# A change to a kernel

A Trainium2 kernel in Tile. Each change is traced through the code before it is run; then its result is given, and at the end why.

## The inputs

From the reference program:

~~~python
D_MODEL = 1024
BATCH = 1
SEQ = 512
DEPTH = 2
N_A_LAYERS = DEPTH // 2
N_B_LAYERS = DEPTH - N_A_LAYERS
GDN_HEADS = D_MODEL // 128
GDN_DK = 128
GDN_DV = 128
CONV_K = 4
CHUNK = 64
GDN_HK = GDN_HEADS * GDN_DK
GDN_HV = GDN_HEADS * GDN_DV
GDN_IN = 2 * GDN_HK + 2 * GDN_HV + 2 * GDN_HEADS
DIFF_HEADS = D_MODEL // 256
DIFF_DH = 128
DIFF_QW = DIFF_HEADS * 2 * DIFF_DH
DIFF_VW = DIFF_HEADS * 2 * DIFF_DH
ROT_DIM = DIFF_DH // 4
ROPE_THETA = 500000.0
Q_BLOCK = 128
D_FF = 4 * D_MODEL
EPS = 1e-6
kernel_name = "yoco_gdn_diffattn_adaln_trunk"
_drawn_inputs = setup_inputs
def setup_inputs(seed: int = 0) -> dict:
    key = jax.random.key(seed)
    ks = jax.random.split(key, 32)
    D = D_MODEL
    def nrm(k, shape, scale):
        return jax.random.normal(k, shape, jnp.float32) * scale
    dt = jnp.exp(jax.random.uniform(ks[8], (N_A_LAYERS, GDN_HEADS), jnp.float32) * (math.log(0.1) - math.log(0.001)) + math.log(0.001))
    return {
        "x": nrm(ks[0], (BATCH, SEQ, D), 1.0),
        "c": nrm(ks[1], (BATCH, D), 1.0),
        "mod_w": nrm(ks[2], (DEPTH, D, 6 * D), 0.5 * D ** -0.5),
        "mod_b": nrm(ks[3], (DEPTH, 6 * D), 0.02),
        "norm_mix_g": 1.0 + nrm(ks[4], (DEPTH, D), 0.02),
        "norm_mlp_g": 1.0 + nrm(ks[5], (DEPTH, D), 0.02),
        "a_w_in": nrm(ks[6], (N_A_LAYERS, D, GDN_IN), D ** -0.5),
        "a_conv_w": nrm(ks[7], (N_A_LAYERS, CONV_K, 2 * GDN_HK + GDN_HV), CONV_K ** -0.5),
        "a_log": jnp.log(jax.random.uniform(ks[9], (N_A_LAYERS, GDN_HEADS), jnp.float32, 1.0, 16.0)),
        "a_dt_bias": dt + jnp.log(-jnp.expm1(-dt)),
        "a_out_norm_g": 1.0 + nrm(ks[10], (N_A_LAYERS, GDN_DV), 0.02),
        "a_w_out": nrm(ks[11], (N_A_LAYERS, GDN_HV, D), GDN_HV ** -0.5),
        "kv_mod_w": nrm(ks[12], (D, 2 * D), 0.5 * D ** -0.5),
        "kv_mod_b": nrm(ks[13], (2 * D,), 0.02),
        "kv_norm_g": 1.0 + nrm(ks[14], (D,), 0.02),
        "kv_w": nrm(ks[15], (D, DIFF_HEADS * 2 * DIFF_DH + DIFF_VW), D ** -0.5),
        "b_w_q": nrm(ks[16], (N_B_LAYERS, D, DIFF_QW), D ** -0.5),
        "b_lambda": nrm(ks[17], (N_B_LAYERS, 4, DIFF_DH), 0.1),
        "b_subln_g": 1.0 + nrm(ks[18], (N_B_LAYERS, 2 * DIFF_DH), 0.02),
        "b_w_out": nrm(ks[19], (N_B_LAYERS, DIFF_VW, D), DIFF_VW ** -0.5),
        "mlp_w1": nrm(ks[20], (DEPTH, D, D_FF), D ** -0.5),
        "mlp_w2": nrm(ks[21], (DEPTH, D_FF, D), D_FF ** -0.5),
        "final_g": 1.0 + nrm(ks[22], (D,), 0.02),
    }
def setup_inputs(seed=0):
    import zlib
    import numpy as np
    out = dict(_drawn_inputs(seed))
    spreads = {}
    factors = {'norm_mix_g': 7.625,
     'norm_mlp_g': 4.502,
     'a_out_norm_g': 8.0,
     'kv_mod_b': 7.272,
     'kv_norm_g': 27.911,
     'b_subln_g': 64.0,
     'final_g': 8.111}
    for name, (base, spread) in spreads.items():
        noise = np.random.default_rng([zlib.crc32(name.encode()), seed]).standard_normal(out[name].shape)
        drawn = base * np.exp(spread * noise) if base else spread * noise
        out[name] = __import__('jax').numpy.asarray(drawn.astype(out[name].dtype))
    for name, factor in factors.items():
        out[name] = (out[name] * factor).astype(out[name].dtype)
    return out
~~~

## The kernel

This version passes the check below.

~~~python
import math
from contextlib import ExitStack
import numpy as np
import concourse.bass as bass
import concourse.tile as tile
from concourse import mybir
from concourse._compat import with_exitstack
F32 = mybir.dt.float32
F32R = mybir.dt.float32r
AF = mybir.ActivationFunctionType
ALU = mybir.AluOpType
AX = mybir.AxisListType
PSUM = bass.MemoryType.PSUM
P = 128
D = 1024
KT = D // P
S = 512
NT = S // P
H = 8
DFF = 4096
EPS = 1e-6
ROT = 32
LAM_INIT = 0.8 - 0.6 * math.exp(-0.3)
NEG = -1.0e30
SUB = 16
C_MODB = 0
C_KVMODB = C_MODB + 96
C_GMIX = C_KVMODB + 16
C_GMLP = C_GMIX + 16
C_GKV = C_GMLP + 16
C_GFIN = C_GKV + 8
C_CONV = C_GFIN + 8
C_OUTG = C_CONV + 96
C_SUBG = C_OUTG + 1
C_LAM = C_SUBG + 2
N_COLS = C_LAM + 4
M_ID = 0
M_LE = 128
M_GT = 256
M_L1 = 384
M_LV = 512
M_CAUSAL = M_LV + 128
N_MASK = M_CAUSAL + 128
def host_masks():
    i = np.arange(P)
    m = np.zeros((P, N_MASK), np.float32)
    m[:, M_ID:M_ID + P] = np.eye(P)
    m[:, M_LE:M_LE + P] = i[:, None] <= i[None, :]
    m[:, M_GT:M_GT + P] = i[:, None] > i[None, :]
    m[:, M_L1:M_L1 + P] = (i[:, None] // SUB) == (i[None, :] // SUB)
    same = (i[:, None] // (2 * SUB)) == (i[None, :] // (2 * SUB))
    low = (i[:, None] // SUB % 2 == 1) & (i[None, :] // SUB % 2 == 0)
    m[:, M_LV:M_LV + P] = same & low
    m[:, M_CAUSAL:M_CAUSAL + P] = np.where(i[None, :] <= i[:, None], 0.0, NEG)
    return m
def host_rope():
    pos = np.arange(S, dtype=np.float32)
    e = (-np.arange(0, ROT, 2, dtype=np.float32) / np.float32(ROT)).astype(np.float64)
    inv = (500000.0 ** e).astype(np.float32)
    fr = (pos[:, None] * inv[None, :]).astype(np.float32).astype(np.float64)
    c, s = np.cos(fr).T, np.sin(fr).T
    return np.stack([np.concatenate([c, c]), np.concatenate([-s, s])]).astype(np.float32)
@with_exitstack
def trunk_kernel(ctx: ExitStack, tc: tile.TileContext, a, outT, dbg=None):
    nc = tc.nc
    V, G, A, T = nc.vector, nc.gpsimd, nc.scalar, nc.tensor
    count = [0]
    def nm(s):
        count[0] += 1
        return f"{s}_{count[0]}"
    def open_pool(name, side="left", bufs=1):
        st = ExitStack()
        p = st.enter_context(tc.tile_pool(name=nm(name), bufs=bufs, side=side, reuse_waits="tile"))
        return p, st
    cp = ctx.enter_context(tc.tile_pool(name="cp", bufs=1))
    wp = ctx.enter_context(tc.tile_pool(name="wp", bufs=4))
    tp = ctx.enter_context(tc.tile_pool(name="tp", bufs=6))
    hp = ctx.enter_context(tc.tile_pool(name="hp", bufs=16))
    xp = ctx.enter_context(tc.tile_pool(name="xp", bufs=KT))
    np_ = ctx.enter_context(tc.tile_pool(name="np", bufs=2))
    dp = ctx.enter_context(tc.tile_pool(name="dp", bufs=3, space=bass.MemoryType.DRAM))
    c_pool, c_st = open_pool("cs", "right")
    pools = {}
    ps_stack = [None]
    def psum_split(**tags):
        if ps_stack[0] is not None:
            ps_stack[0].close()
        st = ps_stack[0] = ExitStack()
        pools["p"] = st.enter_context(tc.tile_pool(name=nm("ps"), space=PSUM, reuse_waits="tile", bufs=1))
        pools["n"] = tags
    def big(pool, tag, bufs, dt=F32):
        return pool.tile([P, S], dt, tag=tag, name=nm(tag), bufs=bufs)
    def col(n, name="c"):
        return tp.tile([P, n], F32, tag=f"{name}{n}", name=nm(name))
    def bank(tag):
        return pools["p"].tile([P, S], F32, tag=tag, name=nm("p" + tag), bufs=pools["n"][tag])
    def dump(name, ap):
        if dbg is not None and name in dbg:
            nc.sync.dma_start(dbg[name], ap)
    def bc(ap, n):
        return ap.unsqueeze(2).to_broadcast([ap.shape[0], ap.shape[1], n])
    def v3(ap, n=P):
        return ap.rearrange("p (u f) -> p u f", f=n)
    psum_split(j=3, a=2, i=2, r=1)
    xs = [None] * KT
    x_in = a["xT"].rearrange("(k p) s -> p k s", p=P)
    def load_x():
        t = []
        for k in range(KT):
            xt = big(xp, "x", KT)
            nc.sync.dma_start(xt, x_in[:, k])
            t.append(xt)
        return t
    xs = load_x()
    cs = c_pool.tile([P, D], F32, name="cs")
    crow = cs[0:1, :]
    nc.scalar.dma_start(crow, a["c"])
    cols = cp.tile([P, N_COLS], F32, name="cols")
    nc.scalar.dma_start(cols, a["cols"])
    mask = cp.tile([P, N_MASK], F32, name="mask")
    nc.sync.dma_start(mask, a["masks"])
    rows = cp.tile([P, 16], F32, name="rows")
    nc.scalar.dma_start(rows[:, 0:8], a["a_log"].partition_broadcast(P).rearrange("p a b -> p (a b)"))
    nc.scalar.dma_start(rows[:, 8:16], a["a_dt_bias"].partition_broadcast(P).rearrange("p a b -> p (a b)"))
    ones = cp.tile([P, P], F32, name="ones")
    V.memset(ones, 1.0)
    for n in range(2):
        pcs = bank("a")
        T.matmul(pcs, lhsT=ones[0:1, :], rhs=crow[:, n * S:(n + 1) * S], start=True, stop=True)
        A.activation(cs[:, n * S:(n + 1) * S], pcs, AF.Silu)
    ident = mask[:, M_ID:M_ID + P]
    m_le = mask[:, M_LE:M_LE + P]
    m_gt = mask[:, M_GT:M_GT + P]
    def cc(base, n=1):
        return cols[:, base:base + n]
    mod = cp.tile([P, 112], F32, name="mod")
    raw_mod = cp.tile([P, 112], F32, name="raw_mod")
    gsc = cp.tile([P, 40], F32, name="gsc")
    def mod_col(c, pool, bufs, after=None):
        src = a["mod_wT"][c * P:(c + 1) * P, :] if c < 96 else a["kv_mod_wT"][(c - 96) * P:(c - 95) * P, :]
        w = pool.tile([P, D], F32, tag="mw", name=nm("mw"), bufs=bufs)
        if after is not None:
            G.tensor_copy(w[0:1, 0:1], after[0:1, 0:1])
        nc.sync.dma_start(w, src)
        V.scalar_tensor_tensor(out=w, in0=w, scalar=1.0, in1=cs, op0=ALU.mult, op1=ALU.mult,
                               accum_out=raw_mod[:, c:c + 1])
    def mod_bias(lo, hi):
        V.tensor_tensor(out=mod[:, lo:hi], in0=raw_mod[:, lo:hi], in1=cols[:, lo:hi], op=ALU.add)
    def mod_gsc(j, sc, g, n=8):
        V.scalar_tensor_tensor(out=gsc[:, j:j + n], in0=mod[:, sc:sc + n], scalar=1.0,
                               in1=cc(g, n), op0=ALU.add, op1=ALU.mult)
    SH1, SC1, GT1, SH2, SC2, GT2 = [8 * i for i in range(6)]
    mhalf = cp.tile([P, 8], F32, name="mhalf")
    G.memset(mhalf, -0.5)
    eye = cp.tile([32, SUB, SUB], F32, name="eye")
    nc.scalar.dma_start(eye, a["eye"])
    FULL, HALVES = slice(0, S), (slice(0, 256), slice(256, 512))
    class Norm:
        def __init__(self, tag, eng=V):
            self.acc, self.seen, self.tag, self.eng = np_.tile([P, S], F32, tag="acc", name=nm("acc"), bufs=1), set(), tag, eng
        def feed(self, x, sl):
            n = sl.stop - sl.start
            if sl.start not in self.seen:
                self.seen |= {sl.start, sl.start + (256 if n == S else 0)}
                A.activation(self.acc[:, sl], x[:, sl], AF.Square)
            else:
                sq = np_.tile([P, n], F32, tag="nsq", name=nm("nsq"))
                A.activation(sq, x[:, sl], AF.Square)
                self.eng.tensor_tensor(out=self.acc[:, sl], in0=self.acc[:, sl], in1=sq, op=ALU.add)
        def finish(self, sl):
            t0, n = sl.start // P, (sl.stop - sl.start) // P
            ps = bank(self.tag)
            for t in range(n):
                T.matmul(ps[:, t:t + 1], lhsT=self.acc[:, (t0 + t) * P:(t0 + t + 1) * P], rhs=ones[:, 0:1],
                         start=True, stop=True)
            r = col(4, "rs")
            V.tensor_scalar(out=r[:, 0:n], in0=ps[:, 0:n], scalar1=1.0 / D, scalar2=EPS, op0=ALU.mult, op1=ALU.add)
            G.tensor_tensor(out=r[:, 0:n], in0=r[:, 0:n], in1=mhalf[:, 0:n], op=ALU.pow)
            rb = bank(self.tag)
            for t in range(n):
                T.transpose(rb[:, t * P:(t + 1) * P], r[:, t:t + 1].to_broadcast([P, P]), ident)
            return rb[:, 0:n * P]
    def h_tiles(pool=None, tag="h", bufs=16):
        t = [big(pool or hp, tag, bufs, F32R) for _ in range(2 * KT)]
        return t[0::2], t[1::2]
    def modulate(k, x, rb, gs, sh, hi, lo, sl):
        t = np_.tile([P, sl.stop - sl.start], F32, tag="nt", name=nm("nt"))
        V.scalar_tensor_tensor(out=t, in0=x[k][:, sl], scalar=gsc[:, gs + k:gs + k + 1], in1=rb,
                               op0=ALU.mult, op1=ALU.mult)
        A.activation(hi[k][:, sl], t, AF.Identity, bias=mod[:, sh + k:sh + k + 1])
        V.scalar_tensor_tensor(out=lo[k][:, sl], in0=t, scalar=mod[:, sh + k:sh + k + 1],
                               in1=hi[k][:, sl].bitcast(F32), op0=ALU.add, op1=ALU.subtract)
    def lo_of(out, x, hi, n=0):
        (V if n else G).tensor_tensor(out=out, in0=x, in1=hi.bitcast(F32), op=ALU.subtract)
    def weights(srcs, shape, eng=0):
        raw = wp.tile([P] + shape, F32, tag="raw", name=nm("raw"), bufs=3)
        for dst, src in srcs(raw):
            nc.sync.dma_start(dst, src)
        wh = wp.tile([P] + shape, F32R, tag="wh", name=nm("wh"))
        A.activation(wh, raw, AF.Copy)
        wl = wp.tile([P] + shape, F32R, tag="wl", name=nm("wl"))
        lo_of(wl, raw, wh, eng)
        return wh, wl
    def three(ps, wh, wl, xh, xl, first, last, skip=False):
        T.matmul(ps, lhsT=wh, rhs=xh, start=first, stop=False, skip_group_check=skip)
        T.matmul(ps, lhsT=wh, rhs=xl, start=False, stop=False, skip_group_check=skip)
        T.matmul(ps, lhsT=wl, rhs=xh, start=False, stop=last, skip_group_check=skip)
    def cols_of(w, c0, n=S, r0=0):
        v = w.rearrange("(k p) c -> p k c", p=P)
        return lambda k0, nk: (lambda t: [(t, v[:, r0 + k0:r0 + k0 + nk, c0:c0 + n])])
    def pair(src, k0, ntile):
        return weights(src(k0, 2), [2, ntile * P])
    def mm_pair(ps, w, k0, nk, xh, xl, sl=FULL, skip=False):
        wh, wl = w
        for j in range(len(ps)):
            for k in range(2):
                three(ps[j][:, sl], wh[:, k, j * P:(j + 1) * P], wl[:, k, j * P:(j + 1) * P],
                      xh[k0 + k][:, sl], xl[k0 + k][:, sl], k0 + k == 0 and sl.start == 0, k0 + k == nk - 1, skip)
    def proj_T(src, nk, xh, xl, ntile=4):
        ps = [bank("j") for _ in range(ntile)]
        for k0 in range(0, nk, 2):
            mm_pair(ps, pair(src, k0, ntile), k0, nk, xh, xl)
        return ps
    def proj_halves(src, nk, xh, xl, done=None):
        ps = [bank("j") for _ in range(4)]
        for k0 in range(0, nk - 8, 2):
            w = pair(src, k0, 4)
            for sl in HALVES:
                mm_pair(ps, w, k0, nk, xh, xl, sl, True)
        ws = [pair(src, k0, 4) for k0 in range(nk - 8, nk, 2)]
        for sl in HALVES:
            for n, w in enumerate(ws):
                mm_pair(ps, w, nk - 8 + 2 * n, nk, xh, xl, sl, True)
            if done is not None:
                done(sl, ps)
        return ps
    def proj_N(src, nk, xh, xl):
        ps = [bank("j") for _ in range(NT)]
        for k0 in range(0, nk, 2):
            wh, wl = pair(src, k0, 4)
            for t in range(NT):
                for k in range(2):
                    a_h, a_l = xh[k0 + k][:, t * P:(t + 1) * P], xl[k0 + k][:, t * P:(t + 1) * P]
                    first, last = k0 + k == 0, k0 + k == nk - 1
                    T.matmul(ps[t], lhsT=a_h, rhs=wh[:, k], start=first, stop=False)
                    T.matmul(ps[t], lhsT=a_h, rhs=wl[:, k], start=False, stop=False)
                    T.matmul(ps[t], lhsT=a_l, rhs=wh[:, k], start=False, stop=last)
        return ps
    def add_resid(x, j0, ps, gt, sl=FULL, norm=None):
        for j in range(4):
            d = j0 + j
            V.scalar_tensor_tensor(out=x[d][:, sl], in0=ps[j][:, sl], scalar=mod[:, gt + d:gt + d + 1], in1=x[d][:, sl],
                                   op0=ALU.mult, op1=ALU.add)
            if norm is not None:
                norm.feed(x[d], sl)
    def close_block(w, r0, nk, xh, xl, gt, after):
        norm = Norm("n")
        ps = proj_T(cols_of(w, 0, r0=r0), nk, xh, xl)
        add_resid(xs, 0, ps, gt, norm=norm)
        def done(sl, ps):
            add_resid(xs, 4, ps, gt, sl, norm)
            after(sl, norm.finish(sl))
        proj_halves(cols_of(w, S, r0=r0), nk, xh, xl, done)
    m_pool, m_st = open_pool("m", "right")
    norm = Norm("a")
    for k in range(KT):
        norm.feed(xs[k], FULL)
    rb = norm.finish(FULL)
    hh, hl = h_tiles()
    w_in = a["a_w_in"]
    v_in = w_in[:, 0:3072].rearrange("(k p) (t c) -> p k t c", p=P, t=3)
    def head_weights(h, k0, eng=0):
        return weights(lambda t: [(t[:, :, i, :], v_in[:, k0:k0 + 2, i, h * P:(h + 1) * P]) for i in range(3)],
                       [2, 3, P], eng)
    def head_pair(ps, w, k0):
        for j in (1, 0, 2):
            for k in range(2):
                three(ps[j], w[0][:, k, j], w[1][:, k, j], hh[k0 + k], hl[k0 + k], k0 + k == 0, k0 + k == KT - 1)
    ph = [[bank(t) for t in tags] for tags in ("jjj", "iir")]
    for k0 in range(0, KT, 2):
        ws = []
        for h in range(2):
            k = k0 + h
            mod_col(SH1 + k, m_pool, 5)
            mod_col(SC1 + k, m_pool, 5)
            both = slice(k, k + 9, 8)
            V.tensor_tensor(out=mod[:, both], in0=raw_mod[:, both], in1=cols[:, both], op=ALU.add)
            mod_gsc(k, SC1 + k, C_GMIX + k, 1)
            modulate(k, xs, rb, 0, SH1, hh, hl, FULL)
            ws.append(head_weights(h, k0))
        if k0 == 0:
            wg = weights(cols_of(w_in, 4112 - P, P)(0, KT), [KT, P])
        if k0 == KT - 2:
            pg = bank("a")
            for k in range(KT):
                three(pg, wg[0][:, k], wg[1][:, k], hh[k], hl[k], k == 0, k == KT - 1)
        for h in range(2):
            head_pair(ph[h], ws[h], k0)
    m_st.close()
    m_pool, m_st = open_pool("m", "right")
    g_pool, g_st = open_pool("g", "right")
    dump("h0", hh[0].bitcast(F32))
    gsb = big(g_pool, "sqk", 1)
    A.activation(gsb[96:128, :], pg[96:128, :], AF.Copy)
    pgt = bank("a")
    for t in range(NT):
        T.transpose(pgt[:, t * 32:(t + 1) * 32], gsb[96:128, t * P:(t + 1) * P], ident[96:128, 96:128])
    ab = cp.tile([P, NT, 32], F32, name="ab")
    V.tensor_copy(ab, pgt[:, 0:NT * 32].rearrange("p (t f) -> p t f", f=32))
    a_in, b_in = ab[:, :, 16:24], ab[:, :, 24:32]
    def gt_(name):
        return cp.tile([P, NT, H], F32, name=name)
    u, e, w, l, g = gt_("g_u"), gt_("g_e"), gt_("g_w"), gt_("g_l"), gt_("g_g")
    na, beta = cp.tile([P, H], F32, name="na"), gt_("beta")
    V.tensor_tensor(out=u, in0=a_in, in1=rows[:, 8:16].unsqueeze(1).to_broadcast([P, NT, H]), op=ALU.add)
    V.scalar_tensor_tensor(out=e, in0=u, scalar=-1.0, in1=u, op0=ALU.mult, op1=ALU.max)
    A.activation(e, e, AF.Exp, scale=-1.0)
    V.tensor_scalar(out=w, in0=e, scalar1=1.0, scalar2=None, op0=ALU.add)
    A.activation(l, w, AF.Ln)
    A.activation(na, rows[:, 0:8], AF.Exp)
    A.activation(beta, b_in, AF.Exp, scale=-1.0)
    V.scalar_tensor_tensor(out=g, in0=w, scalar=-1.0, in1=e, op0=ALU.add, op1=ALU.subtract)
    V.reciprocal(w, w)
    V.tensor_tensor(out=g, in0=g, in1=w, op=ALU.mult)
    V.tensor_tensor(out=l, in0=l, in1=g, op=ALU.subtract)
    V.scalar_tensor_tensor(out=l, in0=u, scalar=0.0, in1=l, op0=ALU.max, op1=ALU.add)
    V.scalar_tensor_tensor(out=g, in0=l, scalar=-1.0, in1=na.unsqueeze(1).to_broadcast([P, NT, H]),
                           op0=ALU.mult, op1=ALU.mult)
    V.tensor_scalar(out=beta, in0=beta, scalar1=1.0, scalar2=None, op0=ALU.add)
    V.reciprocal(beta, beta)
    g_hi, g_lo = cp.tile([P, NT, H], F32R, name="g_hi"), cp.tile([P, NT, H], F32R, name="g_lo")
    A.activation(g_hi, g, AF.Copy)
    V.tensor_tensor(out=g_lo, in0=g, in1=g_hi.bitcast(F32), op=ALU.subtract)
    m_gtr = cp.tile([P, P], F32R, name="m_gtr")
    A.activation(m_gtr, m_gt, AF.Copy)
    dump("g", g)
    dump("beta", beta)
    pc = bank("a")
    gf = g.rearrange("p t h -> p (t h)")
    T.matmul(pc[:, 0:32], lhsT=m_le, rhs=gf, start=True, stop=True)
    T.matmul(pc[:, 32:64], lhsT=m_gt, rhs=gf, start=True, stop=True)
    T.matmul(pc[:, 64:96], lhsT=ones, rhs=gf, start=True, stop=True)
    eg_all = cp.tile([P, 3, NT, H], F32, name="eg_all")
    A.activation(eg_all.rearrange("p a t h -> p (a t h)"), pc[:, 0:96], AF.Exp)
    eg, kde, gl = eg_all[:, 0], eg_all[:, 1], eg_all[:, 2]
    neg = gt_("neg")
    V.tensor_scalar(out=neg, in0=eg, scalar1=-1.0, scalar2=None, op0=ALU.mult)
    def conv_silu(ps, tile_idx):
        w = C_CONV + 4 * tile_idx
        acc = big(g_pool, "cv", 8)
        A.activation(acc, ps, AF.Copy, scale=cc(w + 3))
        for s in (1, 2, 3):
            V.scalar_tensor_tensor(out=acc[:, s:], in0=ps[:, :S - s], scalar=cc(w + 3 - s), in1=acc[:, s:],
                                   op0=ALU.mult, op1=ALU.add)
        A.activation(acc, acc, AF.Silu)
        return acc
    qT, kT, vT, oT = [None] * H, [None] * H, [None] * H, [None] * H
    def proj_head(h):
        if h < 2:
            ps = ph[h]
        else:
            ps = [bank("j") for _ in range(3)]
            for k0 in range(0, KT, 2):
                head_pair(ps, head_weights(h, k0), k0)
        kT[h] = conv_silu(ps[1], 8 + h)
        qT[h] = conv_silu(ps[0], h)
        vT[h] = conv_silu(ps[2], 16 + h)
    def uu(t, n):
        return t[:, n * P:(n + 1) * P]
    def m4(ap):
        return ap.unsqueeze(1).to_broadcast([P, 4, P])
    m_sub = mask[:, M_L1:M_L1 + P]
    def gdn(h):
        def natural(src, tag="a"):
            ps = bank(tag)
            for c in range(NT):
                T.transpose(uu(ps, c), uu(src, c), ident)
            return ps
        def sumsq(src, tag):
            sq = big(g_pool, tag, 1)
            A.activation(sq, src, AF.Square)
            ss = col(4, tag)
            V.tensor_reduce(out=ss, in_=v3(sq), axis=AX.X, op=ALU.add)
            return ss
        pd = bank("a")
        for n, gx in enumerate((g_hi, g_lo)):
            gm = big(g_pool, "gm", 1, F32R)
            for c in range(NT):
                G.tensor_scalar(out=uu(gm, c), in0=m_le, scalar1=gx[:, c, h:h + 1].bitcast(F32), scalar2=0.0,
                                op0=ALU.mult, op1=ALU.add)
            T.matmul(pd, lhsT=m_gtr, rhs=gm, start=n == 0, stop=n == 1)
        ex = big(g_pool, "ex", 2)
        A.activation(ex, pd, AF.Exp)
        G.tensor_tensor(out=v3(ex), in0=v3(ex), in1=m4(m_le), op=ALU.mult)
        pk = natural(kT[h])
        kn = big(g_pool, "kn", 2)
        A.activation(kn, pk, AF.Copy)
        ssk = sumsq(kn, "sqk")
        V.tensor_scalar(out=ssk, in0=ssk, scalar1=EPS, scalar2=None, op0=ALU.add)
        rk = col(4, "rk")
        G.tensor_tensor(out=rk, in0=ssk, in1=mhalf[:, 0:4], op=ALU.pow)
        sj = col(4, "sj")
        V.tensor_tensor(out=sj, in0=rk, in1=rk, op=ALU.mult)
        V.tensor_tensor(out=sj, in0=sj, in1=beta[:, :, h], op=ALU.mult)
        bq = [big(g_pool, "bq", 4) for _ in range(2)]
        for c in range(NT):
            if c % 2 == 0:
                ps = bank("a")
            o = (c % 2) * 256
            T.matmul(ps[:, o:o + P], lhsT=uu(kT[h], c), rhs=uu(kT[h], c), start=True, stop=True)
            T.matmul(ps[:, o + P:o + 256], lhsT=uu(kT[h], c), rhs=uu(qT[h], c), start=True, stop=True)
            V.scalar_tensor_tensor(out=v3(bq[c // 2][:, o:o + 256]), in0=v3(ps[:, o:o + 256]), scalar=sj[:, c:c + 1],
                                   in1=uu(ex, c).unsqueeze(1).to_broadcast([P, 2, P]), op0=ALU.mult, op1=ALU.mult)
        def B(n):
            return bq[n // 2][:, (n % 2) * 256:(n % 2) * 256 + P]
        def ATT(n):
            return bq[n // 2][:, (n % 2) * 256 + P:(n % 2) * 256 + 256]
        db = big(g_pool, "db", 1)
        for n in range(2):
            V.tensor_tensor(out=v3(db[:, n * 256:(n + 1) * 256]),
                            in0=bq[n].rearrange("p (u t f) -> p u t f", u=2, t=2)[:, :, 0, :],
                            in1=m_sub.unsqueeze(1).to_broadcast([P, 2, P]), op=ALU.mult)
        dc = g_pool.tile([P, 4, SUB], F32, tag="dc", name=nm("dc"), bufs=2)
        V.tensor_reduce(out=dc, in_=db.rearrange("p (u b c) -> p u c b", u=4, c=SUB), axis=AX.X, op=ALU.add)
        d1 = dp.tile([4, P, SUB], F32, tag="d1", name=nm("d1"))
        nc.sync.dma_start(d1.rearrange("u p c -> p u c"), dc)
        mt = g_pool.tile([32, SUB, SUB], F32, tag="mt", name=nm("mt"), bufs=2)
        nc.sync.dma_start(mt.rearrange("p r c -> p (r c)"), d1.rearrange("u (b r) c -> (u b) (r c)", r=SUB))
        xv = g_pool.tile([32, SUB, SUB], F32, tag="xv", name=nm("xv"), bufs=2)
        pr = g_pool.tile([32, SUB, SUB], F32, tag="pr", name=nm("pr"), bufs=2)
        G.tensor_copy(xv, eye)
        for s in range(SUB - 1):
            shp = [32, SUB - 1 - s, s + 1]
            V.tensor_tensor(out=pr[:, s + 1:, :s + 1], in0=mt[:, s, s + 1:].unsqueeze(2).to_broadcast(shp),
                            in1=xv[:, s, :s + 1].unsqueeze(1).to_broadcast(shp), op=ALU.mult)
            V.tensor_tensor(out=xv[:, s + 1:, :s + 1], in0=xv[:, s + 1:, :s + 1], in1=pr[:, s + 1:, :s + 1],
                            op=ALU.subtract)
        d2 = dp.tile([32, SUB * SUB], F32, tag="d2", name=nm("d2"))
        nc.sync.dma_start(d2, xv.rearrange("p r c -> p (r c)"))
        tc_ = g_pool.tile([P, 4, SUB], F32, tag="tc", name=nm("tc"), bufs=2)
        nc.sync.dma_start(tc_, d2.rearrange("(u b) (r c) -> (b r) u c", u=4, r=SUB))
        t_ = big(g_pool, "t", 2)
        V.tensor_tensor(out=t_.rearrange("p (u b c) -> p u b c", u=4, c=SUB),
                        in0=tc_.unsqueeze(2).to_broadcast([P, 4, P // SUB, SUB]),
                        in1=m4(m_sub).rearrange("p u (b c) -> p u b c", c=SUB), op=ALU.mult)
        pt = bank("i")
        for n in range(4):
            T.transpose(uu(pt, n), uu(t_, n), ident)
        z = big(g_pool, "z", 2)
        A.activation(z, pt, AF.Copy)
        pu = bank("i")
        for n in range(4):
            T.matmul(uu(pu, n), lhsT=B(n), rhs=uu(t_, n), start=True, stop=True)
        um = big(g_pool, "um", 2)
        V.tensor_tensor(out=v3(um), in0=v3(pu), in1=m4(mask[:, M_LV:M_LV + P]), op=ALU.mult)
        pt = bank("i")
        for n in range(4):
            T.matmul(uu(pt, n), lhsT=uu(z, n), rhs=uu(um, n), start=True, stop=True)
        pz = bank("i")
        for n in range(4):
            T.matmul(uu(pz, n), lhsT=uu(um, n), rhs=uu(z, n), start=True, stop=True)
        V.tensor_tensor(out=t_, in0=t_, in1=pt, op=ALU.subtract)
        V.tensor_tensor(out=z, in0=z, in1=pz, op=ALU.subtract)
        for b in (32, 64):
            lows = (0, 64) if b == 32 else (0,)
            pu = bank("i")
            um = big(g_pool, "um", 2)
            for lo in lows:
                p0, p1 = slice(lo, lo + b), slice(lo + b, lo + 2 * b)
                for n in range(4):
                    T.matmul(pu[p1, n * b:(n + 1) * b], lhsT=B(n)[p0, p1], rhs=uu(t_, n)[p0, p0], start=True, stop=True)
                V.tensor_copy(um[p1, 0:4 * b], pu[p1, 0:4 * b])
            pz = bank("i")
            for lo in lows:
                p0, p1 = slice(lo, lo + b), slice(lo + b, lo + 2 * b)
                if b == 32 and lo == 0:
                    for n in range(4):
                        T.matmul(pz[p1, n * b:(n + 1) * b], lhsT=uu(z, n)[p1, p1], rhs=um[p1, n * b:(n + 1) * b],
                                 start=True, stop=True)
                    V.tensor_tensor(out=v3(t_)[p1, :, p0], in0=v3(t_)[p1, :, p0],
                                    in1=v3(pz[p1, 0:4 * b], b), op=ALU.subtract)
                for n in range(4):
                    T.matmul(pz[p0, n * b:(n + 1) * b], lhsT=um[p1, n * b:(n + 1) * b], rhs=uu(z, n)[p1, p1],
                             start=True, stop=True)
                V.tensor_tensor(out=v3(z)[p0, :, p1], in0=v3(z)[p0, :, p1], in1=v3(pz[p0, 0:4 * b], b),
                                op=ALU.subtract)
        nk = col(4, "nk")
        V.tensor_tensor(out=nk, in0=ssk, in1=rk, op=ALU.mult)
        kd = col(4, "kd")
        V.tensor_tensor(out=kd, in0=sj, in1=kde[:, :, h], op=ALU.mult)
        G.tensor_tensor(out=v3(kn), in0=v3(kn), in1=bc(kd, P), op=ALU.mult)
        pv = natural(vT[h])
        vn = big(g_pool, "vn", 2)
        V.tensor_tensor(out=v3(vn), in0=v3(pv), in1=bc(nk, P), op=ALU.mult)
        ssq = sumsq(natural(qT[h]), "sqq")
        V.tensor_scalar(out=ssq, in0=ssq, scalar1=float(P), scalar2=EPS * P, op0=ALU.mult, op1=ALU.add)
        rq = col(4, "rq")
        G.tensor_tensor(out=rq, in0=ssq, in1=mhalf[:, 0:4], op=ALU.pow)
        st = g_pool.tile([P, P], F32, tag="st", name=nm("st"), bufs=2)
        o = big(g_pool, "o", 2)
        for c in range(NT):
            if c > 0:
                ps = bank("r")
                T.matmul(ps[:, 0:P], lhsT=uu(kT[h], c), rhs=st, start=True, stop=True)
                T.matmul(ps[:, P:256], lhsT=uu(qT[h], c), rhs=st, start=True, stop=True)
                r = g_pool.tile([P, P], F32, tag="r", name=nm("r"), bufs=2)
                V.scalar_tensor_tensor(out=r, in0=ps[:, 0:P], scalar=neg[:, c, h:h + 1], in1=uu(vn, c),
                                       op0=ALU.mult, op1=ALU.add)
                A.activation(uu(o, c), ps[:, P:256], AF.Copy, scale=eg[:, c, h:h + 1])
            else:
                r = uu(vn, 0)
            if c == 0:
                ps = bank("r")
            pb = ps[:, 256:512]
            T.matmul(pb[:, 0:P], lhsT=uu(z, c), rhs=r, start=True, stop=True)
            y = g_pool.tile([P, P], F32, tag="y", name=nm("y"), bufs=2)
            V.tensor_copy(y, pb[:, 0:P])
            if c < NT - 1:
                T.matmul(pb[:, P:256], lhsT=uu(kn, c), rhs=y, start=True, stop=True)
                if c == 0:
                    V.tensor_copy(st, pb[:, P:256])
                else:
                    V.scalar_tensor_tensor(out=st, in0=st, scalar=gl[:, c, h:h + 1], in1=pb[:, P:256],
                                           op0=ALU.mult, op1=ALU.add)
            T.matmul(ps[:, 0:P], lhsT=ATT(c), rhs=y, start=True, stop=True)
            if c == 0:
                A.activation(uu(o, 0), ps[:, 0:P], AF.Copy)
            else:
                V.tensor_tensor(out=uu(o, c), in0=ps[:, 0:P], in1=uu(o, c), op=ALU.add)
        so = sumsq(o, "sqo")
        V.tensor_tensor(out=so, in0=so, in1=rq, op=ALU.mult)
        V.tensor_tensor(out=so, in0=so, in1=rq, op=ALU.mult)
        V.tensor_scalar(out=so, in0=so, scalar1=1.0 / P, scalar2=EPS, op0=ALU.mult, op1=ALU.add)
        ro = col(4, "ro")
        G.tensor_tensor(out=ro, in0=so, in1=mhalf[:, 0:4], op=ALU.pow)
        V.tensor_tensor(out=ro, in0=ro, in1=rq, op=ALU.mult)
        G.tensor_tensor(out=v3(o), in0=v3(o), in1=bc(ro, P), op=ALU.mult)
        oT[h] = big(xp, "x", KT)
        A.activation(oT[h], natural(o, "r"), AF.Copy, scale=cc(C_OUTG))
        if sz[h] is not None:
            gated(h)
    sz = [None] * H
    def gate(h0, n):
        ps = proj_T(cols_of(w_in, 3072 + P * h0, P * n), KT, hh, hl, ntile=n)
        for j in range(n):
            h = h0 + j
            sz[h] = big(g_pool, "sz", 4)
            A.activation(sz[h], ps[j], AF.Silu)
            if oT[h] is not None:
                gated(h)
    def gated(h):
        G.tensor_tensor(out=oT[h], in0=sz[h], in1=oT[h], op=ALU.mult)
    for h in range(H):
        proj_head(h)
        gdn(h)
        if h == 6:
            for c in range(16, 40):
                mod_col(c, m_pool, 2)
            mod_bias(16, 40)
            mod_gsc(8, SC2, C_GMLP)
    for i in range(0, H, 2):
        gate(i, 2)
    g_st.close()
    m_st.close()
    ogh, ogl = h_tiles()
    for h in range(H):
        A.activation(ogh[h], oT[h], AF.Copy)
        lo_of(ogl[h], oT[h], ogh[h])
    xs = load_x()
    psum_split(j=4, n=4)
    uh, ul = ogh, ogl
    close_block(a["a_w_out"], 0, KT, ogh, ogl, GT1,
                lambda sl, rb: [modulate(k, xs, rb, 8, SH2, uh, ul, sl) for k in range(KT)])
    dump("x1", xs[0])
    def mlp(layer, hh, hl, after):
        w1 = a["mlp_w1"][layer]
        w2 = a["mlp_w2"][layer]
        u_pool, u_st = open_pool("u")
        if layer == 0:
            m_pool, m_st = open_pool("m", "right")
            for c in range(40, 112):
                mod_col(c, m_pool, 2, hh[7].bitcast(F32) if c < 42 else None)
                if c == 47:
                    mod_bias(40, 48)
            mod_bias(48, 112)
            for j, sc, g_ in ((16, 48 + SC1, C_GMIX + 8), (24, 48 + SC2, C_GMLP + 8), (32, 104, C_GKV)):
                mod_gsc(j, sc, g_)
            m_st.close()
            c_st.close()
        for half in range(2):
            uh, ul = [], []
            for q in range(4):
                ps = (proj_halves if half == q == 0 else proj_T)(cols_of(w1, 2048 * half + 512 * q), KT, hh, hl)
                for j in range(4):
                    r = big(u_pool, "r", 3)
                    A.activation(r, ps[j], AF.Relu)
                    V.tensor_tensor(out=r, in0=r, in1=r, op=ALU.mult)
                    h = big(u_pool, "u", 32, F32R)
                    A.activation(h, r, AF.Copy)
                    l = big(u_pool, "u", 32, F32R)
                    V.tensor_tensor(out=l, in0=r, in1=h.bitcast(F32), op=ALU.subtract)
                    uh.append(h)
                    ul.append(l)
            gt = 48 * layer + GT2
            if half == 0:
                for q in range(2):
                    add_resid(xs, 4 * q, proj_T(cols_of(w2, 512 * q), 16, uh, ul), gt)
            else:
                close_block(w2, 16, 16, uh, ul, gt, after)
        u_st.close()
    qh, ql = h_tiles()
    rbs = []
    def after0(sl, rb):
        rbs.append(rb)
        for k in range(KT):
            modulate(k, xs, rb, 16, 48 + SH1, qh, ql, sl)
    mlp(0, uh, ul, after0)
    dump("x2", xs[0])
    s_pool, s_st = open_pool("s", "right")
    t_pool, t_st = open_pool("t", "right")
    rope = t_pool.tile([ROT, 2, S], F32, name="rope")
    nc.scalar.dma_start(rope, a["rope"].rearrange("t p s -> p t s"))
    lam = cp.tile([P, 8], F32, name="lam")
    lp = cols[:, C_LAM:C_LAM + 4]
    V.tensor_tensor(out=lam[:, 0:1], in0=lp[:, 0:1], in1=lp[:, 1:2], op=ALU.mult)
    V.tensor_tensor(out=lam[:, 1:2], in0=lp[:, 2:3], in1=lp[:, 3:4], op=ALU.mult)
    pl = bank("n")
    T.matmul(pl[:, 0:2], lhsT=ones, rhs=lam[:, 0:2], start=True, stop=True)
    A.activation(lam[:, 2:4], pl[:, 0:2], AF.Exp)
    V.scalar_tensor_tensor(out=lam[:, 4:5], in0=lam[:, 3:4], scalar=-LAM_INIT, in1=lam[:, 2:3],
                           op0=ALU.add, op1=ALU.subtract)
    nlam = lam[:, 4:5]
    subg = cp.tile([P, 2], F32, name="subg")
    V.tensor_scalar(out=subg, in0=cc(C_SUBG, 2), scalar1=1.0 - LAM_INIT, scalar2=None, op0=ALU.mult)
    NS = 34
    def sl(dt=F32):
        return big(s_pool, "s", NS, dt)
    def roped(ps):
        t = sl()
        A.activation(t, ps, AF.Copy)
        sw = t_pool.tile([32, S], F32, tag="sw", name=nm("sw"), bufs=2)
        nc.sync.dma_start(sw[0:16, :], t[16:32, :])
        nc.sync.dma_start(sw[16:32, :], t[0:16, :])
        G.tensor_tensor(out=t[0:32, :], in0=t[0:32, :], in1=rope[:, 0], op=ALU.mult)
        V.tensor_tensor(out=sw, in0=sw, in1=rope[:, 1], op=ALU.mult)
        V.tensor_tensor(out=t[0:32, :], in0=t[0:32, :], in1=sw, op=ALU.add)
        return t
    kh, kl = h_tiles(s_pool, "s", NS)
    qr = [roped(t) for t in proj_halves(cols_of(a["b_w_q"], 0), KT, qh, ql)]
    for n, s_ in enumerate(HALVES):
        for k in range(KT):
            modulate(k, xs, rbs[n], 32, 96, kh, kl, s_)
    qr += [roped(t) for t in proj_T(cols_of(a["b_w_q"], S), KT, qh, ql)]
    psum_split(j=2, s=2, t=1, o=1)
    dump("q0", qr[0])
    kr, vv = {}, {}
    def quad(src, k0):
        return weights(src(k0, 4), [4, 256])
    def proj_kv(h):
        src = cols_of(a["kv_w"], 256 * h, 256)
        ps = [bank("j") for _ in range(2)]
        for k0 in (0, 4):
            wh, wl = quad(src, k0)
            for j in range(2):
                for k in range(4):
                    three(ps[j], wh[:, k, j * P:(j + 1) * P], wl[:, k, j * P:(j + 1) * P], kh[k0 + k], kl[k0 + k],
                          k0 + k == 0, k0 + k == KT - 1)
        for j in range(2):
            kr[2 * h + j] = roped(ps[j])
        src = cols_of(a["kv_w"], 1024 + 256 * h, 256)
        ps = [bank("j") for _ in range(2)]
        for k0 in (0, 4):
            wh, wl = quad(src, k0)
            for t in range(NT):
                o = ps[t // 2][:, t % 2 * 256:t % 2 * 256 + 256]
                for k in range(4):
                    a_h, a_l = kh[k0 + k][:, t * P:(t + 1) * P], kl[k0 + k][:, t * P:(t + 1) * P]
                    first, last = k0 + k == 0 and t % 2 == 0, k0 + k == KT - 1
                    T.matmul(o, lhsT=a_h, rhs=wh[:, k], start=first, stop=False, skip_group_check=True)
                    T.matmul(o, lhsT=a_h, rhs=wl[:, k], start=False, stop=False, skip_group_check=True)
                    T.matmul(o, lhsT=a_l, rhs=wh[:, k], start=False, stop=last, skip_group_check=True)
        vv[h] = [sl() for _ in range(2)]
        for n in range(2):
            A.activation(vv[h][n], ps[n], AF.Copy)
    scale = 128 ** -0.5
    oh, ol = h_tiles()
    def attend(h):
        for i in range(NT):
            L = (i + 1) * P
            tk = slice(i * P, (i + 1) * P)
            ps = pools["p"].tile([P, 2, S], F32, tag="s", name=nm("pss"), bufs=pools["n"]["s"])
            for m in range(2):
                T.matmul(ps[:, m, 0:L], lhsT=qr[2 * h + m][:, tk], rhs=kr[2 * h + m][:, 0:L], start=True, stop=True)
            V.tensor_tensor(out=ps[:, :, L - P:L], in0=ps[:, :, L - P:L],
                            in1=mask[:, M_CAUSAL:M_CAUSAL + P].unsqueeze(1).to_broadcast([P, 2, P]), op=ALU.add)
            mx = col(2, "mx")
            V.tensor_reduce(out=mx, in_=ps[:, :, 0:L], axis=AX.X, op=ALU.max)
            V.tensor_scalar(out=mx, in0=mx, scalar1=-scale, scalar2=None, op0=ALU.mult)
            sm = col(2, "sm")
            pr = t_pool.tile([P, 2, S], F32, tag="pr", name=nm("pr"), bufs=2)
            for m in range(2):
                A.activation(pr[:, m, 0:L], ps[:, m, 0:L], AF.Exp, bias=mx[:, m:m + 1], scale=scale,
                             accum_out=sm[:, m:m + 1])
            rs = col(2, "rs2")
            V.reciprocal(rs, sm)
            cf = col(1, "cf")
            V.scalar_tensor_tensor(out=cf, in0=rs[:, 1:2], scalar=nlam, in1=sm[:, 0:1], op0=ALU.mult, op1=ALU.mult)
            V.scalar_tensor_tensor(out=pr[:, 0, 0:L], in0=pr[:, 1, 0:L], scalar=cf, in1=pr[:, 0, 0:L],
                                   op0=ALU.mult, op1=ALU.add)
            pt = bank("t")
            for t in range(i + 1):
                T.transpose(pt[:, t * P:(t + 1) * P], pr[:, 0, t * P:(t + 1) * P], ident)
            aT = big(t_pool, "aT", 2)
            A.activation(aT[:, 0:L], pt[:, 0:L], AF.Copy)
            po = bank("o")
            for t in range(i + 1):
                T.matmul(po[:, 0:256], lhsT=aT[:, t * P:(t + 1) * P],
                         rhs=vv[h][t // 2][:, t % 2 * 256:t % 2 * 256 + 256], start=t == 0, stop=t == i)
            on = t_pool.tile([P, 256], F32, tag="on", name=nm("on"), bufs=2)
            ss = col(1, "s2")
            A.activation(on, po[:, 0:256], AF.Square, accum_out=ss)
            V.tensor_scalar(out=ss, in0=ss, scalar1=rs[:, 0:1], scalar2=rs[:, 0:1], op0=ALU.mult, op1=ALU.mult)
            V.tensor_scalar(out=ss, in0=ss, scalar1=1.0 / 256, scalar2=EPS, op0=ALU.mult, op1=ALU.add)
            ro = col(1, "r1")
            G.tensor_tensor(out=ro, in0=ss, in1=mhalf[:, 0:1], op=ALU.pow)
            V.tensor_tensor(out=ro, in0=ro, in1=rs[:, 0:1], op=ALU.mult)
            V.tensor_scalar(out=on, in0=po[:, 0:256], scalar1=ro, scalar2=None, op0=ALU.mult)
            for j in range(2):
                T.transpose(po[:, 256 + j * P:256 + (j + 1) * P], on[:, j * P:(j + 1) * P], ident)
            og = t_pool.tile([P, 2, P], F32, tag="og", name=nm("og"), bufs=2)
            V.tensor_tensor(out=og, in0=po[:, 256:512].rearrange("p (j f) -> p j f", j=2), in1=bc(subg, P), op=ALU.mult)
            for j in range(2):
                d = 2 * h + j
                A.activation(oh[d][:, tk], og[:, j], AF.Copy)
                G.tensor_tensor(out=ol[d][:, tk], in0=og[:, j], in1=oh[d][:, tk].bitcast(F32), op=ALU.subtract)
    proj_kv(0)
    for h in range(4):
        if h < 3:
            proj_kv(h + 1)
        attend(h)
    t_st.close()
    s_st.close()
    dump("ao", oh[0].bitcast(F32))
    psum_split(j=4, n=4)
    uh, ul = oh, ol
    close_block(a["b_w_out"], 0, KT, oh, ol, 48 + GT1,
                lambda sl, rb: [modulate(k, xs, rb, 24, 48 + SH2, uh, ul, sl) for k in range(KT)])
    dump("x3", xs[0])
    def final(sl, rb):
        for k in range(KT):
            V.scalar_tensor_tensor(out=xs[k][:, sl], in0=xs[k][:, sl], scalar=cc(C_GFIN + k), in1=rb,
                                   op0=ALU.mult, op1=ALU.mult)
            nc.sync.dma_start(outT[k * P:(k + 1) * P, sl], xs[k][:, sl])
    mlp(1, uh, ul, final)
    ps_stack[0].close()
def host_inputs(inp):
    f = {k: np.asarray(v) for k, v in inp.items()}
    def cl(v):
        return v.reshape(-1, P).T
    conv = f["a_conv_w"][0].reshape(4, 24, P).transpose(2, 1, 0).reshape(P, 96)
    packed = np.concatenate(
        [cl(f["mod_b"]), cl(f["kv_mod_b"]), cl(f["norm_mix_g"]), cl(f["norm_mlp_g"]), cl(f["kv_norm_g"]),
         cl(f["final_g"]), conv, cl(f["a_out_norm_g"]), cl(f["b_subln_g"]), cl(f["b_lambda"])], axis=1)
    assert packed.shape == (P, N_COLS)
    r = {
        "xT": f["x"][0].T,
        "cols": packed,
        "masks": host_masks(),
        "rope": host_rope(),
        "eye": np.tile(np.eye(SUB, dtype=np.float32)[None], (32, 1, 1)),
        "c": f["c"],
        "a_log": f["a_log"],
        "a_dt_bias": f["a_dt_bias"],
        "mod_wT": f["mod_w"].transpose(0, 2, 1).reshape(12288, D),
        "kv_mod_wT": f["kv_mod_w"].T,
        "a_w_in": f["a_w_in"][0],
        "a_w_out": f["a_w_out"][0],
        "kv_w": f["kv_w"],
        "b_w_q": f["b_w_q"][0],
        "b_w_out": f["b_w_out"][0],
        "mlp_w1": f["mlp_w1"],
        "mlp_w2": f["mlp_w2"],
    }
    return {k: np.ascontiguousarray(v) for k, v in r.items()}
def kernel(**inputs):
    import concourse.bacc as bacc
    from concourse.bass_utils import run_bass_kernel_spmd
    nc = bacc.Bacc("TRN2", target_bir_lowering=False, num_devices=1)
    arrays, args = {}, {}
    for name, v in host_inputs(inputs).items():
        arrays[f"in_{name}_dram"] = v
        args[name] = nc.dram_tensor(f"in_{name}_dram", v.shape, mybir.dt.from_np(v.dtype), kind="ExternalInput").ap()
    outT = nc.dram_tensor("out_0_dram", (D, S), F32, kind="ExternalOutput").ap()
    with tile.TileContext(nc) as tc:
        trunk_kernel(tc, args, outT)
    r = run_bass_kernel_spmd(nc, [arrays], core_ids=[0])
    return np.ascontiguousarray(r.results[0]["out_0_dram"].T)[None]
~~~

## The check

Each version is built for the chip and then run in the instruction-level simulator with its race detector on. The run must end, and the outputs must be finite and agree with the reference within bounds. A version can fail by a data race, a semaphore race, a deadlock, NaN or inf, wrong values, a read of memory that it has not written, or a refusal by the build. The simulator fills memory that was never written with NaN and refuses most reads of bytes that still belong to an earlier tile. Tile gives a tile its slot at its first write; tiles of one tag take their slots in the order in which the code first writes them, while other ready work may be reordered; a deadlock over slots is found when the kernel is built.

## Change 1, to the kernel above

~~~diff
--- before.py
+++ after.py
@@ -23,6 +23,8 @@
 LAM_INIT = 0.8 - 0.6 * math.exp(-0.3)
 NEG = -1.0e30
 SUB = 16
+RAW = 4
+CV = 12
 C_MODB = 0
 C_KVMODB = C_MODB + 96
 C_GMIX = C_KVMODB + 16
@@ -136,14 +138,19 @@
     mod = cp.tile([P, 112], F32, name="mod")
     raw_mod = cp.tile([P, 112], F32, name="raw_mod")
     gsc = cp.tile([P, 40], F32, name="gsc")
-    def mod_col(c, pool, bufs, after=None):
+    queue, rate = [], [0]
+    def mod_col(c):
         src = a["mod_wT"][c * P:(c + 1) * P, :] if c < 96 else a["kv_mod_wT"][(c - 96) * P:(c - 95) * P, :]
-        w = pool.tile([P, D], F32, tag="mw", name=nm("mw"), bufs=bufs)
-        if after is not None:
-            G.tensor_copy(w[0:1, 0:1], after[0:1, 0:1])
+        w = wp.tile([P, D], F32, tag="raw", name=nm("mw"), bufs=RAW)
         nc.sync.dma_start(w, src)
         V.scalar_tensor_tensor(out=w, in0=w, scalar=1.0, in1=cs, op0=ALU.mult, op1=ALU.mult,
                                accum_out=raw_mod[:, c:c + 1])
+    def mod_next(n):
+        for _ in range(min(n, len(queue))):
+            c, then = queue.pop(0)
+            mod_col(c)
+            for f in then:
+                f()
     def mod_bias(lo, hi):
         V.tensor_tensor(out=mod[:, lo:hi], in0=raw_mod[:, lo:hi], in1=cols[:, lo:hi], op=ALU.add)
     def mod_gsc(j, sc, g, n=8):
@@ -193,13 +200,14 @@
     def lo_of(out, x, hi, n=0):
         (V if n else G).tensor_tensor(out=out, in0=x, in1=hi.bitcast(F32), op=ALU.subtract)
     def weights(srcs, shape, eng=0):
-        raw = wp.tile([P] + shape, F32, tag="raw", name=nm("raw"), bufs=3)
+        raw = wp.tile([P] + shape, F32, tag="raw", name=nm("raw"), bufs=RAW)
         for dst, src in srcs(raw):
             nc.sync.dma_start(dst, src)
         wh = wp.tile([P] + shape, F32R, tag="wh", name=nm("wh"))
         A.activation(wh, raw, AF.Copy)
         wl = wp.tile([P] + shape, F32R, tag="wl", name=nm("wl"))
         lo_of(wl, raw, wh, eng)
+        mod_next(rate[0])
         return wh, wl
     def three(ps, wh, wl, xh, xl, first, last, skip=False):
         T.matmul(ps, lhsT=wh, rhs=xh, start=first, stop=False, skip_group_check=skip)
@@ -261,7 +269,6 @@
             add_resid(xs, 4, ps, gt, sl, norm)
             after(sl, norm.finish(sl))
         proj_halves(cols_of(w, S, r0=r0), nk, xh, xl, done)
-    m_pool, m_st = open_pool("m", "right")
     norm = Norm("a")
     for k in range(KT):
         norm.feed(xs[k], FULL)
@@ -281,8 +288,8 @@
         ws = []
         for h in range(2):
             k = k0 + h
-            mod_col(SH1 + k, m_pool, 5)
-            mod_col(SC1 + k, m_pool, 5)
+            mod_col(SH1 + k)
+            mod_col(SC1 + k)
             both = slice(k, k + 9, 8)
             V.tensor_tensor(out=mod[:, both], in0=raw_mod[:, both], in1=cols[:, both], op=ALU.add)
             mod_gsc(k, SC1 + k, C_GMIX + k, 1)
@@ -296,8 +303,6 @@
                 three(pg, wg[0][:, k], wg[1][:, k], hh[k], hl[k], k == 0, k == KT - 1)
         for h in range(2):
             head_pair(ph[h], ws[h], k0)
-    m_st.close()
-    m_pool, m_st = open_pool("m", "right")
     g_pool, g_st = open_pool("g", "right")
     dump("h0", hh[0].bitcast(F32))
     gsb = big(g_pool, "sqk", 1)
@@ -347,7 +352,7 @@
     V.tensor_scalar(out=neg, in0=eg, scalar1=-1.0, scalar2=None, op0=ALU.mult)
     def conv_silu(ps, tile_idx):
         w = C_CONV + 4 * tile_idx
-        acc = big(g_pool, "cv", 8)
+        acc = big(g_pool, "cv", CV)
         A.activation(acc, ps, AF.Copy, scale=cc(w + 3))
         for s in (1, 2, 3):
             V.scalar_tensor_tensor(out=acc[:, s:], in0=ps[:, :S - s], scalar=cc(w + 3 - s), in1=acc[:, s:],
@@ -544,7 +549,7 @@
         ps = proj_T(cols_of(w_in, 3072 + P * h0, P * n), KT, hh, hl, ntile=n)
         for j in range(n):
             h = h0 + j
-            sz[h] = big(g_pool, "sz", 4)
+            sz[h] = big(g_pool, "cv", CV)
             A.activation(sz[h], ps[j], AF.Silu)
             if oT[h] is not None:
                 gated(h)
@@ -553,15 +558,19 @@
     for h in range(H):
         proj_head(h)
         gdn(h)
-        if h == 6:
-            for c in range(16, 40):
-                mod_col(c, m_pool, 2)
-            mod_bias(16, 40)
-            mod_gsc(8, SC2, C_GMLP)
     for i in range(0, H, 2):
         gate(i, 2)
+    for c in range(16, 24):
+        mod_col(c)
+    mod_bias(16, 24)
+    for c in range(24, 112):
+        queue.append((c, []))
+    for c, j, sc, g_ in ((40, 8, SC2, C_GMLP), (64, 16, 48 + SC1, C_GMIX + 8), (88, 24, 48 + SC2, C_GMLP + 8), (112, 32, 104, C_GKV)):
+        queue[c - 25][1].append(lambda j=j, sc=sc, g_=g_: mod_gsc(j, sc, g_))
+    for c in range(32, 113, 8):
+        queue[c - 25][1].insert(0, lambda c=c: mod_bias(c - 8, c))
+    rate[0] = 2
     g_st.close()
-    m_st.close()
     ogh, ogl = h_tiles()
     for h in range(H):
         A.activation(ogh[h], oT[h], AF.Copy)
@@ -576,17 +585,6 @@
         w1 = a["mlp_w1"][layer]
         w2 = a["mlp_w2"][layer]
         u_pool, u_st = open_pool("u")
-        if layer == 0:
-            m_pool, m_st = open_pool("m", "right")
-            for c in range(40, 112):
-                mod_col(c, m_pool, 2, hh[7].bitcast(F32) if c < 42 else None)
-                if c == 47:
-                    mod_bias(40, 48)
-            mod_bias(48, 112)
-            for j, sc, g_ in ((16, 48 + SC1, C_GMIX + 8), (24, 48 + SC2, C_GMLP + 8), (32, 104, C_GKV)):
-                mod_gsc(j, sc, g_)
-            m_st.close()
-            c_st.close()
         for half in range(2):
             uh, ul = [], []
             for q in range(4):
@@ -614,7 +612,10 @@
         rbs.append(rb)
         for k in range(KT):
             modulate(k, xs, rb, 16, 48 + SH1, qh, ql, sl)
+    rate[0] = 2
     mlp(0, uh, ul, after0)
+    rate[0] = 0
+    c_st.close()
     dump("x2", xs[0])
     s_pool, s_st = open_pool("s", "right")
     t_pool, t_st = open_pool("t", "right")
@@ -632,7 +633,7 @@
     nlam = lam[:, 4:5]
     subg = cp.tile([P, 2], F32, name="subg")
     V.tensor_scalar(out=subg, in0=cc(C_SUBG, 2), scalar1=1.0 - LAM_INIT, scalar2=None, op0=ALU.mult)
-    NS = 34
+    NS = 32
     def sl(dt=F32):
         return big(s_pool, "s", NS, dt)
     def roped(ps):
~~~

### Trace

**Step 1. Diff by hunk.**
- Constants `RAW = 4`, `CV = 12`.
- `mod_col` loses its pool, its buffer count and the `G.tensor_copy`. Its [P, 1024] F32 tile moves to tag "raw" of `wp`. `queue`, `rate` and `mod_next` are new.
- `weights`: "raw" goes from 3 to 4 buffers and `mod_next(rate[0])` runs at the end.
- First phase: `m_pool` (5 slots) goes and 16 `mod_col` calls use "raw".
- Both `m_st` pools around the heads go.
- `conv_silu`: "cv" 8 to 12. `sz` moves from tag "sz" (4) to "cv".
- Columns 16..39 no longer run at h == 6. 16..23 run after the gates and 24..111 are queued, with biases and gsc as callbacks.
- `mlp`: the layer 0 column block and `c_st.close()` go; the close now follows `mlp(0, ...)`.
- `NS` 34 to 32.

**Step 2. Shapes in tag "raw".** Weight tiles are [2,512], [2,256], [2,3,128], [8,128] and [4,256] F32, so at most 4096 B. `mod_col` uses [P, 1024], also 4096 B. Both sites give `bufs=RAW`. Sizes and counts agree.

**Step 3. Does "raw" form a slot cycle?** First phase, k0=0, first writes: m0, m8, w(h0), m1, m9, w(h1), wg. The fifth tile, m9, needs a freed slot, such as m0's, freed by `V.scalar_tensor_tensor(out=w, in0=w, ...)`, written earlier. w(h1) needs another, such as m8's, likewise earlier. wg needs one more, such as w(h0)'s, freed after its `wh` copy and `lo_of`. At k0=2, the tags "wh"/"wl" hold h0, h1 and wg; w(h0) takes the fourth and w(h1) needs the k0=0 matmuls of `head_pair(ph[0], ...)`. Those need `hh[0]`, `hh[1]`, `hl[0]`, `hl[1]` and weights already written. The last round frees it with the `pg` matmuls. Every wait points backwards in the code.

In `proj_halves`, `ws` holds four pairs against four "wh" slots before the matmuls. `mod_next` inside them takes only "raw", whose readers are the copy, the subtraction and the V multiply, all already written. No matmul holds "raw", so this closes.

**Step 4. Are the columns ready when read?** `queue` has 88 entries, entry i being column 24+i. `queue[c - 25]` is column c-1, and 112-25 = 87 is the last index. The gsc callback is appended, then the bias is put in by `insert(0, ...)`, so for 40 the order is bias(32,40), then gsc. Default arguments fix the lambda values.

First `close_block`: `GT1` is 16..23, closed by `mod_bias(16, 24)`. `proj_T` makes four `weights` calls and `proj_halves` four, all before `done`: 8×2 = 16 columns, 24..39. `after` reads `mod[24..31]` and `gsc[8..15]`, which need columns 24..39. The count is exact: column 39 goes with the eighth call, and `ws = [...]` completes before `done(sl, ps)`.

**Step 5. The 72 columns in `mlp(0)`.** Half 0 makes 4×4 = 16 calls before the first `add_resid`: 32 columns, 40..71, so GT2 (40..47) has been biased. w2 adds 8 calls per q: 32 calls, 64 columns, through 103. The last 8 go in the first four calls of half 1. `close_block(w2, ...)` and `after0` read 48..55 and `gsc[16..23]` (56..63). Later reads are GT1 64..71, SH2 72..79, `gsc[24..31]` (80..87), GT2 88..95, 96..103 and `gsc[32..39]` (104..111). The callback sites c=64, 88, 112 follow biases ending at those numbers. All 112 columns are written: 0..15, 16..23, 24..111.

**Step 6. `cs` lifetime.** The last `mod_col` runs in half 1 of `mlp(0)`, and `c_st.close()` follows it. On the right side `g_pool` lies above `c_pool` and is closed earlier, so the close is at the top of that stack. `s_pool` then covers `cs`'s bytes; `reuse_waits="tile"` makes new tiles wait for the old ones. `rate[0]` is then 0 and the queue empty.

**Step 7. What did the removed `G.tensor_copy` guard?** It touched one element of the new tile, which the DMA then overwrote. It held the load back in time and carried no data. The DMA writes all 1024 columns on 128 partitions, so no unwritten byte is read.

**Step 8. Tag "cv".** First writes: k, q, v for 8 heads (24 tiles), then sz 0..7. Tile 13 (head 4) needs a slot from head 0, released after `gdn(0)`. The sz tiles come after `gdn(7)` in code, and each is released by `gated(h)`, since every `oT[h]` exists by then. Counted in code order, at most 3 + 8 = 11 are live even if none of the sz tiles is freed. The "j" banks taken by `gate` come after head 7's convolutions. No cycle.

**Step 9. Does NS = 32 run out?** First writes in "s": qr 0..3 (4), kh/kl (20), qr 4..7 (24), `proj_kv(0)` (28), `proj_kv(1)` (32). Then `attend(0)` is written before `proj_kv(2)`. It releases qr0, qr1, kr0, kr1 and two vv, leaving 26, and `proj_kv(2)` makes 30. `attend(1)` releases six: 24, then `proj_kv(3)` makes 28.

Would strict rotation matter? Tile 35 would then want qr2's slot, which `attend(1)` still needs. But slots are allocated from a free pool, so any of the six serves. `attend(0)` uses banks "s", "t", "o", while the waiting projection holds only "j", so it can finish.

**Step 10. Space.** For attention: `wp` grows by one 4096 B slot and "s" shrinks by 2×2048 B = 4096 B, so the net change is 0 B. The absolute sum: cp about 9444 B, wp 49152, tp at most 3072, hp 32768, xp 16384, np 10240, s 65536, t 24576, total about 211172 B against about 208 KiB.

For the heads: +4096 raw, -8192 m, cv+sz unchanged at 12 slots, net -4096 B. For `mlp(0)`: fixed part 121060 + cs 4096 + u 71680 = 196836 B. The first phase loses 20480 B of m. All fit.

**Step 11. Operands and ordering.** `mod_col` is the old V instruction with SBUF operands starting at partition 0. The bias and gsc callbacks also run on V with SBUF operands. Reads of `mod` and `gsc` on A and V follow their writes in code, so tile tracking orders them. No PSUM bank, DRAM tile or manual semaphore changes. No name `m_pool` remains, and `mod_col` is called with one argument everywhere.

**Step 12. Weighing.** No fault was found. The riskiest place is the "s" tag filled to exactly 32 before `proj_kv(2)`, closed by `attend(0)` standing before it and freeing six slots. Next is the exact count at column 39, closed by the `ws` list before `done`. The forecast is a pass, with the remaining risk a slot deadlock in "s".

Verdict before the run: it passes the check (chance of passing: 88 in 100).

### Result

The version passed the check.

## Why change 1 passed

A near version read memory that it had not written, or went out of bounds:

~~~text
RuntimeError: Attempt to read data for sbuf tensor gsc_116 (id: 21) accessed memory that's uninitialized
~~~

From that version to this one:

~~~diff
--- before.py
+++ after.py
@@ -570,5 +570,5 @@
     for c in range(32, 113, 8):
         queue[c - 25][1].insert(0, lambda c=c: mod_bias(c - 8, c))
-    rate[0] = 1
+    rate[0] = 2
     g_st.close()
     ogh, ogl = h_tiles()
~~~

The weakest place is the column count in the first `close_block`. Its `after` calls `modulate(k, xs, rb, 8, SH2, ...)`, which reads `gsc[:, 8:16]` and `mod[:, 24:32]`. Those need columns 24..39 from the queue, which moves only inside `weights`.

`proj_T` makes four `weights` calls. `proj_halves` makes four more in `ws = [...]`, before `done`. With `rate[0] = 2` that is 16 columns, 24..39. `mod_gsc(8, SC2, C_GMLP)` hangs on the entry for column 39, behind `mod_bias(32, 40)`, so it is issued last, with no column to spare.

The near version had `rate[0] = 1`. Eight calls reach only column 31. `mod_bias(24, 32)` has then run, so `mod` is ready there, but nothing has written `gsc[:, 8:16]`. `modulate` reads it first as the scalar of its V instruction. The message names tensor `gsc_116` but not the reader; by the same count at rate 1, only the first `close_block` reads `gsc` columns before they are written.

The rule comes from the code and the message: in straight code, Tile by itself orders a read only after writes that stand earlier in the code. Later counts have room: half 0 of `mlp(0)` has 24 calls before GT2 is read (16 for w1, and 8 in the `proj_T` that is evaluated as an argument of the first `add_resid`), and the queue empties in the first four calls of half 1.

On a chip. No chip run of this version is shown, and a pass in the simulator leaves that open.

The trace in hindsight. One count is false, without harm: step 5 gives 16 calls before the first `add_resid`, but its argument `proj_T(cols_of(w2, 512 * q), 16, uh, ul)` makes 8 more first, so there are 24 calls and 48 columns, 40..87. The total of 32 calls for half 0 stands. Step 4 decided it: eight `weights` calls times two give columns 24..39, "column 39 goes with the eighth call". That is the count which the near version misses. The recount of step 10 gives about 9444 B for cp and about 211172 B in total, under about 208 KiB. Step 9 rests partly on builder behaviour, "slots are allocated from a free pool". The pass settles that the "s" tag with 32 slots builds without deadlock, as do "raw" with 4 and "cv" with 12.

To carry over. When precomputation is moved into a queue drained by calls to a helper, count the calls before each consumer, multiply by the rate, and compare with the last entry and its callback that the consumer needs.
